# A change to a kernel

A Trainium2 kernel in raw Bass. Each change is traced through the code before it is run; then its result is given, and at the end why.

## The inputs

From the reference program:

~~~python
D_MODEL = 1024
BATCH = 1
SEQ = 1024
DEPTH = 1
HEAD_DIM = 64
SWA_Q_HEADS = 8
SWA_KV_HEADS = 2
SWA_WINDOW = 128
DIL_HEADS = 4
DIL_PAIRS = ((128, 1), (512, 4), (2048, 16))
MEM_HEADS = 4
MEM_LEN = 256
BLOCK = 128
ROPE_THETA = 10000.0
LN_EPS = 1e-5
RMS_EPS = 1e-6
DEEPNORM_ALPHA = (2 * DEPTH) ** 0.25
DEEPNORM_BETA = (8 * DEPTH) ** -0.25
W_A = SWA_Q_HEADS * HEAD_DIM
W_KV_A = SWA_KV_HEADS * HEAD_DIM
W_B = DIL_HEADS * HEAD_DIM
W_C = MEM_HEADS * HEAD_DIM
D_MIX = W_A + W_B + W_C
IN_SPLITS = (W_A, W_KV_A, W_KV_A, W_B, W_B, W_B, W_C, D_MIX)
D_IN = sum(IN_SPLITS)
kernel_name = "hymba_swa_sink_dilated_mem_deepnorm"
_drawn_inputs = setup_inputs
def setup_inputs(seed: int = 0) -> dict:
    key = jax.random.key(seed)
    ks = jax.random.split(key, 10)
    x = jax.random.normal(ks[0], (BATCH, SEQ, D_MODEL), jnp.float32)
    mem = jax.random.normal(ks[1], (BATCH, MEM_LEN, D_MODEL), jnp.float32)
    w_in = jax.random.normal(ks[2], (DEPTH, D_MODEL, D_IN), jnp.float32) * D_MODEL ** -0.5
    b_in = 0.02 * jax.random.normal(ks[3], (DEPTH, D_IN), jnp.float32)
    w_mem = jax.random.normal(ks[4], (DEPTH, D_MODEL, 2 * W_C), jnp.float32) * D_MODEL ** -0.5
    attn_sinks = 0.5 * jax.random.normal(ks[5], (DEPTH, SWA_Q_HEADS), jnp.float32)
    g_branch = 1.0 + 0.05 * jax.random.normal(ks[6], (DEPTH, D_MIX), jnp.float32)
    w_out = (jax.random.normal(ks[7], (DEPTH, D_MIX, D_MODEL), jnp.float32)
             * D_MIX ** -0.5 * DEEPNORM_BETA)
    ln_gain = 1.0 + 0.05 * jax.random.normal(ks[8], (DEPTH, D_MODEL), jnp.float32)
    ln_bias = 0.02 * jax.random.normal(ks[9], (DEPTH, D_MODEL), jnp.float32)
    return {"x": x, "mem": mem, "w_in": w_in, "b_in": b_in, "w_mem": w_mem,
            "attn_sinks": attn_sinks, "g_branch": g_branch, "w_out": w_out,
            "ln_gain": ln_gain, "ln_bias": ln_bias}
def setup_inputs(seed=0):
    import zlib
    import numpy as np
    out = dict(_drawn_inputs(seed))
    spreads = {}
    factors = {'attn_sinks': 8.0, 'g_branch': 3.866, 'ln_bias': 2.858}
    for name, (base, spread) in spreads.items():
        noise = np.random.default_rng([zlib.crc32(name.encode()), seed]).standard_normal(out[name].shape)
        drawn = base * np.exp(spread * noise) if base else spread * noise
        out[name] = __import__('jax').numpy.asarray(drawn.astype(out[name].dtype))
    for name, factor in factors.items():
        out[name] = (out[name] * factor).astype(out[name].dtype)
    return out
~~~

## The kernel

This version passes the check below. Parts that the changes do not touch are left out, as marked.

~~~python
from contextlib import ExitStack
import numpy as np
import concourse.bass as bass
from concourse import mybir
F32 = mybir.dt.float32
F32R = mybir.dt.float32r
ALU = mybir.AluOpType
ACT = mybir.ActivationFunctionType
AX = mybir.AxisListType
P = 128
SEQ = 1024
DM = 1024
MEM = 256
NB = SEQ // P
NBM = MEM // P
KT = DM // P
HD = 64
HA, GA = 8, 2
# ... lines 19 to 22 left out
DEPTH = 1
ALPHA = float((2 * DEPTH) ** 0.25)
# ... lines 25 to 28 left out
C = 256
HALF = 512
W_A, W_KV, W_B, W_C = HA * HD, GA * HD, HB * HD, HC * HD
# ... lines 32 to 37 left out
FT = (W_A + W_B + W_C) // P
# ... lines 39 to 43 left out
def units():
# ... lines 45 to 48 left out
        b = [("b", i, j, 1, i + 1) for j in range(HB)]
        c = [("c", i, 2 * j, 2, NBM) for j in range(HC // 2)]
        out += [a[0], b[0], a[1], b[1], a[2], b[2], a[3], b[3], c[0], c[1]]
# ... lines 52 to 66 stand in the diff
        return [(0, C * (heads - 1) + nk * P)]
    return [(c, min(c + HALF, nk * P)) for c in range(0, nk * P, HALF)]
def prob_tiles(u):
    kind, i, _, heads, nk = UNITS[u]
    if kind == "b":
        return [(0, t, t * P) for t in range(nk)]
    first = i + 1 - nk if kind == "a" else 0
    return [(hh, first + t, hh * C + t * P) for hh in range(heads) for t in range(nk)]
class Plan:
    def __init__(self):
# ... lines 77 to 81 left out
        self.key_jobs = [n for n, (c, _) in enumerate(self.jobs)
                         if self.chunks[c][0] in ("mk", "kva", "kb")]
        self.steps = [("rows", 0), ("rows", 1), ("rows", 2)]
        for n in range(len(self.jobs)):
# ... lines 86 to 88 left out
            if n - 1 in self.key_jobs:
                self.steps.append(("keys", self.key_jobs.index(n - 1)))
        wide, narrow = [], []
        for what, n in self.steps:
            if what == "rows":
# ... lines 94 to 100 stand in the diff
            if v < len(UNITS):
                narrow.append(("q", v))
            if 0 <= v - 1 < len(UNITS):
                wide += [("scores", v - 1, c) for c in range(len(key_chunks(v - 1)))]
            if 0 <= v - 2 < len(UNITS):
                for c in range(-(-len(prob_tiles(v - 2)) // 4)):
# ... lines 107 to 118 stand in the diff
          ident_d, rope_d, mask_a_d, mask_b_d, out):
    plan = Plan()
    jobs, kinds = plan.jobs, plan.chunks
    n_jobs, n_units = len(jobs), len(UNITS)
    with ExitStack() as ctx:
        def sem(name):
# ... lines 125 to 150 stand in the diff
        top = -(-nc.sbuf_base // 32) * 32
        def at(name, shape, dt, offset):
            return nc.alloc_sbuf_tensor_at(name, shape, dt, offset=offset)
        class Region:
            def __init__(self, size):
# ... lines 156 to 162 left out
        x_hi = at("x_hi", [P, KT, SEQ], F32R, r_x.base)
        x_lo = at("x_lo", [P, KT, SEQ], F32R, lo_half)
        wo_hi = at("wo_hi", [P, FT, DM], F32R, r_x.base)
        wo_raw = at("wo_raw", [P, FT, DM], F32, lo_half)
# ... lines 167 to 180 left out
        zt = at("zt", [P, FT, SEQ], F32, r_z.base)
# ... lines 182 to 187 left out
        gate = [r_s.base + s * 2 * nbytes(KT, P) for s in range(2)]
        g_hi = [at(f"g_hi{s}", [P, KT, P], F32R, o) for s, o in enumerate(gate)]
        g_raw = [at(f"g_raw{s}", [P, KT, P], F32, o + nbytes(KT, P)) for s, o in enumerate(gate)]
        g_lo = [at(f"g_lo{s}", [P, KT, P], F32R, o + nbytes(KT, P)) for s, o in enumerate(gate)]
        gain = at("gain", [P, DM], F32, r_s.base)
        bias = at("bias", [P, DM], F32, r_s.base + nbytes(DM))
        res = [at(f"res{s}", [P, DM], F32, r_s.base + (2 + s) * nbytes(DM)) for s in range(2)]
# ... lines 195 to 209 left out
        gate_e = [at(f"gate_e{s}", [P, HALF], F32, Region(nbytes(HALF)).base) for s in range(2)]
# ... lines 211 to 217 left out
        z_bias, neg_z_bias = small("z_bias", FT), small("neg_z_bias", FT)
# ... lines 219 to 226 left out
        square_out = at("square_out", [P, DM], mybir.dt.bfloat16, Region(2 * DM).base)
        stats, moments = small("stats", 2, 2, 6), small("moments", 2, 2)
        ln_log, ln_rstd, ln_shift = small("ln_log", 2), small("ln_rstd", 2), small("ln_shift", 2)
# ... lines 230 to 237 stand in the diff
            n = turns[key]
            return n, ring[n % len(ring)]
        def slot_of(c):
            return (c + 2) % 3
        def heads_view(ap, n):
            return ap.rearrange("p (h d) -> p h d", h=n)
# ... lines 244 to 247 left out
        def v_tile(u, t, hh):
            kind, _, h0, _, _ = UNITS[u]
# ... lines 250 to 254 left out
        def q_cols(u, hh):
            kind, _, h0, _, _ = UNITS[u]
# ... lines 257 to 268 left out
        block = ctx.enter_context(nc.Block())
        @block.sync
        def _(sp):
            def load_rows(r):
                if r >= 2:
                    sp.wait_ge(narrow_full, plan.narrow["rows", r - 2, 1] + 1)
                src = mem[0, r * P:(r + 1) * P, :] if r < NBM else \
                    x[0, (r - NBM) * P:(r - NBM + 1) * P, :]
                sp.dma_start(rows[r % 2][:, :], src).then_inc(rows_in[r % 2], 16)
            def load_chunk(c):
                if c >= 3:
                    sp.wait_ge(wide_full, plan.wide["job", plan.last_job[c - 3]] + 1)
                _, of_mem, col, _ = kinds[c]
                src = (w_mem if of_mem else w_in)[0, :, col:col + C]
                src = src.rearrange("(k p) n -> p k n", p=P)
                for h in range(2):
                    k = slice(h * KT // 2, (h + 1) * KT // 2)
                    sp.dma_start(w_raw[slot_of(c)][:, k, :], src[:, k, :])\
                      .then_inc(chunk_in[slot_of(c)][h], 16)
            def load_gate(f):
# ... lines 289 to 295 stand in the diff
            load_rows(0)
            sp.dma_start(ident[:, :], ident_d).then_inc(ident_in, 16)
            load_chunk(0)
# ... lines 299 to 303 left out
            sp.dma_start(b_row[:, :], b_in[0, 0:QKV].partition_broadcast(P)).then_inc(bias_in, 16)
            load_rows(4)
            sp.dma_start(rope[:, :, :], rope_d.rearrange("(b p) d -> p b d", p=P)).then_inc(rope_in, 16)
# ... lines 307 to 311 left out
            with nc.allow_non_contiguous_dma(reason="one value per partition"):
                sp.dma_start(z_bias[:, :], b_in[0, COL_Z:].rearrange("(f p) -> p f", p=P))\
                  .then_inc(gate_cols_in, 16)
                sp.dma_start(g_col[:, :], g_branch[0].rearrange("(f p) -> p f", p=P))\
                  .then_inc(gate_cols_in, 16)
            sp.dma_start(sink_row[:, :], sinks[0].partition_broadcast(P)).then_inc(sinks_in, 16)
            sp.dma_start(mask_a[:, :], mask_a_d).then_inc(masks_in, 16)
            sp.dma_start(mask_b[:, :], mask_b_d).then_inc(masks_in, 16)
            for c in range(4, len(kinds)):
# ... lines 321 to 328 stand in the diff
                if i >= 2:
                    sp.wait_ge(stored[i % 2], 16 * (i // 2))
                sp.dma_start(res[i % 2][:, :], x[0, i * P:(i + 1) * P, :]).then_inc(res_in[i % 2], 16)
            load_residual(0)
            load_residual(1)
            for i in range(NB):
                sp.wait_ge(finished, i + 1)
                sp.dma_start(out[0, i * P:(i + 1) * P, :], res[i % 2][:, :]).then_inc(stored[i % 2], 16)
                if i + 2 < NB:
                    load_residual(i + 2)
            for s in range(2):
# ... lines 340 to 352 stand in the diff
                    n, bank = bank_of(narrow, plan.narrow, ("rows", r, h))
                    if n >= 2:
                        pe.wait_ge(narrow_read[n % 2], n // 2)
# ... lines 356 to 359 left out
            def project(n):
# ... lines 361 to 363 left out
                pe.wait_ge(narrow_read[split % 2], split // 2 + 1)
                _, bank = bank_of(wide, plan.wide, ("job", n))
# ... lines 366 to 368 left out
                cols = slice(i * P, (i + 1) * P)
                for h in range(2):
                    pe.wait_ge(chunk_rounded, 2 * c + h + 1)
                    pe.wait_ge(chunk_split, 2 * c + h + 1)
                    for k in range(h * KT // 2, (h + 1) * KT // 2):
                        dst = bank[:, 0:C]
                        pe.matmul(dst, t_hi[:, k, cols], w_hi[s][:, k, :], start=(k == 0), stop=False)
                        pe.matmul(dst, t_hi[:, k, cols], w_lo[s][:, k, :], start=False, stop=False)
                        mm = pe.matmul(dst, t_lo[:, k, cols], w_hi[s][:, k, :], start=False, stop=(k == KT - 1))
                mm.then_inc(wide_full, 1)
            def transpose_keys(k):
                _, heads = key_dst(k)
                if k < NBM:
                    pe.wait_ge(h_read, plan.key_jobs[k] + 1)
# ... lines 383 to 385 left out
                if n >= 2:
                    pe.wait_ge(narrow_read[n % 2], n // 2)
                for h in range(heads):
                    twice = keys2[k % 2][:, h, :, :].rearrange("p a d -> p (a d)")
                    t = pe.transpose(bank[:, h * P:(h + 1) * P], twice, ident[:, :])
                t.then_inc(narrow_full, 1)
# ... lines 392 to 411 stand in the diff
                if n >= 2:
                    pe.wait_ge(narrow_read[n % 2], n // 2)
                pe.wait_ge(q_twice, u + 1)
                for hh in range(heads):
                    twice = q2[u % 2][:, hh, :, :].rearrange("p a d -> p (a d)")
                    t = pe.transpose(bank[:, hh * P:(hh + 1) * P], twice, ident[:, :])
                t.then_inc(narrow_full, 1)
            def score(u):
# ... lines 420 to 432 stand in the diff
                            dst = bank[:, hh * C:hh * C + nk * P]
                            keys = k_a[:, h // (HA // GA), (i + 1 - nk) * P:(i + 1) * P]
                        elif kind == "b":
                            dst, keys = bank[:, 0:hi - lo], k_b[:, h, lo:hi]
                        else:
                            dst, keys = bank[:, hh * C:(hh + 1) * C], k_c[:, h, :]
                        pe.matmul(dst, q_hi[u % 2][:, hh * P:(hh + 1) * P], keys, start=True, stop=False)
                        mm = pe.matmul(dst, q_lo[u % 2][:, hh * P:(hh + 1) * P], keys, start=False, stop=True)
                    mm.then_inc(wide_full, 1)
            def transpose_probs(u):
                pe.wait_ge(probs_ready, u + 1)
                tiles = prob_tiles(u)
                for c, _ in plan.pt_chunks(u):
                    n, bank = bank_of(narrow, plan.narrow, ("probs", u, c))
                    if n >= 2:
                        pe.wait_ge(narrow_read[n % 2], n // 2)
                    for j, (_, _, col) in enumerate(tiles[4 * c:4 * c + 4]):
                        t = pe.transpose(bank[:, j * P:(j + 1) * P], prob[u % 2][:, col:col + P], ident[:, :])
                    t.then_inc(narrow_full, 1)
            def times_v(u):
                heads = UNITS[u][3]
# ... lines 454 to 467 stand in the diff
            def transpose_y(i):
                pe.wait_ge(o_scaled, i + 1)
                for h in range(2):
                    n, bank = bank_of(narrow, plan.narrow, ("y", i, h))
                    if n >= 2:
                        pe.wait_ge(narrow_read[n % 2], n // 2)
                    for j in range(4):
# ... lines 475 to 514 stand in the diff
            def chunk_hi(c):
                s = slot_of(c)
                for h in range(2):
                    act.wait_ge(chunk_in[s][h], 16 * (c // 3 + 1))
                    k = slice(h * KT // 2, (h + 1) * KT // 2)
                    act.activation(w_hi[s][:, k, :], w_raw[s][:, k, :], ACT.Copy).then_inc(chunk_rounded, 1)
            def rows_hi(r):
                for h in range(2):
                    act.wait_ge(narrow_full, plan.narrow["rows", r, h] + 1)
                    _, bank = bank_of(narrow, plan.narrow, ("rows", r, h))
                    dst, i = (mem_hi, r) if r < NBM else (x_hi, r - NBM)
# ... lines 526 to 528 left out
            def keys_hi(k):
                dst, heads = key_dst(k)
                act.wait_ge(narrow_full, plan.narrow["keys", k] + 1)
                _, bank = bank_of(narrow, plan.narrow, ("keys", k))
                act.activation(dst, bank[:, 0:heads * P].rearrange("p (h t) -> p h t", h=heads), ACT.Copy)\
                   .then_inc(keys_rounded, 1)
            def gate_hi(f):
                act.wait_ge(gate_in[f % 2], 16 * (f // 2 + 1))
                act.activation(g_hi[f % 2][:, :, :], g_raw[f % 2][:, :, :], ACT.Copy).then_inc(gate_rounded, 1)
# ... lines 538 to 541 left out
            for what, n in plan.steps:
# ... lines 543 to 546 left out
                else:
                    for c, job in split_at.items():
                        if job == n:
                            chunk_hi(c)
                    if n == n_jobs - 4:
# ... lines 552 to 569 stand in the diff
                _, bank = bank_of(narrow, plan.narrow, ("q", u))
                if u >= 2:
                    act.wait_ge(wide_full, scores_turn(u - 2) + 1)
                act.activation(q_hi[u % 2][:, 0:heads * P], bank[:, 0:heads * P], ACT.Copy, scale=SCALE)\
                   .then_inc(q_rounded, 1)
            def unit_exp(u):
                kind, _, _, heads, nk = UNITS[u]
                s, r = u % 2, u % 4
                act.wait_ge(neg_max, u + 1)
                if kind == "c":
                    _, bank = bank_of(wide, plan.wide, ("scores", u, 0))
                    if u >= 2:
                        act.wait_ge(narrow_full, probs_turn(u - 2) + 1)
                if u >= 4:
                    act.wait_ge(o_done, u - 3)
                for hh in range(heads):
                    cols = slice(hh * C, hh * C + nk * P)
                    src = bank[:, cols] if kind == "c" else prob[s][:, cols]
                    e = act.activation(prob[s][:, cols], src, ACT.Exp, bias=nb[:, r, hh:hh + 1],
                                       accum_out=den[:, r, hh:hh + 1])
                e.then_inc(probs_ready, 1)
                if kind == "a":
                    act.wait_ge(sink_gap_ready, a_index[u] + 1)
                    act.activation(gap_exp[:, r, :], gap[:, r, :], ACT.Exp).then_inc(sink_exp_ready, 1)
            def unit_pt(u):
                for c, w in plan.pt_chunks(u):
                    if w % 2 == 0:
                        act.wait_ge(narrow_full, plan.narrow["probs", u, c] + 1)
                        n, bank = bank_of(narrow, plan.narrow, ("probs", u, c))
                        if w >= 4:
                            act.wait_ge(pv_done, plan.pt_unit[w - 4] + 1)
                        size = P * len(prob_tiles(u)[4 * c:4 * c + 4])
                        act.activation(prob_t[w % 4][:, 0:size], bank[:, 0:size], ACT.Copy).then_inc(narrow_read[n % 2], 1)
            def block_rms(i):
                act.wait_ge(o_done, UB * (i + 1))
                for j, (lo, n) in enumerate(((0, W_A), (W_A, W_B), (W_A + W_B, W_C))):
                    sqr = act.activation(square_out[:, lo:lo + n], qo[:, i, lo:lo + n], ACT.Square, scale=float(n) ** -0.5,
                                         accum_out=sq[:, i % 2, j:j + 1])
                sqr.then_inc(squares, 1)
                act.wait_ge(squares, i + 1)
# ... lines 610 to 638 stand in the diff
                    act.activation(ln_log[:, s:s + 1], moments[:, s, 1:2], ACT.Ln, bias=LN_EPS).then_inc(ln_logged, 1)
# ... lines 640 to 646 stand in the diff
                    act.activation(res[s][:, :], res[s][:, :], ACT.Identity, bias=ln_shift[:, s:s + 1],
                                   scale=ln_rstd[:, s:s + 1]).then_inc(normed, 1)
        @block.vector
        def _(dve):
            def rows_lo(r):
                for h in range(2):
# ... lines 653 to 655 left out
                    ks, cols = slice(4 * h, 4 * h + 4), slice(i * P, (i + 1) * P)
                    dve.tensor_tensor(lo[:, ks, cols], bank[:, :].rearrange("p (k t) -> p k t", k=4),
                                      f32(hi[:, ks, cols]), ALU.subtract).then_inc(narrow_read[n % 2], 1)
            def keys_lo(k):
                dst, heads = key_dst(k)
# ... lines 661 to 665 left out
            def finish_job(n):
# ... lines 667 to 690 left out
                if kind in ("kva", "kb", "q"):
# ... lines 692 to 701 left out
                    half = HD // 2
# ... lines 703 to 707 left out
                    if k is not None:
                        shape = [P, nh, 2, HD]
                        dve.tensor_tensor(keys2[k % 2][:, 0:nh, :, :], r3.unsqueeze(2).to_broadcast(shape),
                                          s3.unsqueeze(2).to_broadcast(shape), ALU.add).then_inc(keys_rotated, 1)
# ... lines 712 to 714 left out
            for what, n in plan.steps:
                {"rows": rows_lo, "job": finish_job, "keys": keys_lo}[what](n)
            dve.wait_ge(gate_cols_in, 32)
# ... lines 718 to 734 stand in the diff
                n, bank = bank_of(narrow, plan.narrow, ("q", u))
                if u >= 2:
                    dve.wait_ge(wide_full, scores_turn(u - 2) + 1)
                dve.scalar_tensor_tensor(q_lo[u % 2][:, 0:heads * P], bank[:, 0:heads * P], SCALE,
                                         f32(q_hi[u % 2][:, 0:heads * P]), ALU.mult, ALU.subtract)\
                   .then_inc(narrow_read[n % 2], 1)
            def unit_max(u):
                kind, i, h0, heads, nk = UNITS[u]
# ... lines 743 to 745 left out
                if kind == "c":
                    dve.wait_ge(wide_full, plan.wide["scores", u, 0] + 1)
                    _, bank = bank_of(wide, plan.wide, ("scores", u, 0))
# ... lines 749 to 753 left out
                for c, (lo, hi) in enumerate(key_chunks(u)):
                    dve.wait_ge(wide_full, plan.wide["scores", u, c] + 1)
                    _, bank = bank_of(wide, plan.wide, ("scores", u, c))
# ... lines 757 to 778 left out
            def unit_pt(u):
                for c, w in plan.pt_chunks(u):
                    if w % 2 == 1:
                        dve.wait_ge(narrow_full, plan.narrow["probs", u, c] + 1)
                        n, bank = bank_of(narrow, plan.narrow, ("probs", u, c))
                        if w >= 4:
                            dve.wait_ge(pv_done, plan.pt_unit[w - 4] + 1)
                        size = P * len(prob_tiles(u)[4 * c:4 * c + 4])
                        dve.tensor_copy(prob_t[w % 4][:, 0:size], bank[:, 0:size]).then_inc(narrow_read[n % 2], 1)
            def unit_out(u):
                kind, i, _, heads, _ = UNITS[u]
                r = u % 4
                dve.wait_ge(probs_ready, u + 1)
                total = den
                if kind == "a":
                    dve.wait_ge(sink_exp_ready, a_index[u] + 1)
                    dve.tensor_tensor(den_all[:, r, :], den[:, r, :], gap_exp[:, r, :], ALU.add)\
                       .then_inc(den_sum, 1)
                    dve.wait_ge(den_sum, a_index[u] + 1)
                    total = den_all
                dve.reciprocal(rden[:, r, 0:heads], total[:, r, 0:heads]).then_inc(den_rcp, 1)
                dve.wait_ge(den_rcp, u + 1)
# ... lines 801 to 841 stand in the diff
                        n, bank = bank_of(narrow, plan.narrow, ("y", i, h))
# ... lines 843 to 849 stand in the diff
                    for h in range(2):
                        bs = dve.bn_stats(stats[:, s, h, :], res[s][:, h * HALF:(h + 1) * HALF])
# ... lines 852 to 858 stand in the diff
                    dve.scalar_tensor_tensor(ln_shift[:, s:s + 1], moments[:, s, 0:1], -1.0, ln_rstd[:, s:s + 1],
                                             ALU.mult, ALU.mult).then_inc(ln_shift_ready, 1)
        @block.gpsimd
        def _(pool):
            for c in range(len(kinds)):
                s = slot_of(c)
                for h in range(2):
                    pool.wait_ge(chunk_rounded, 2 * c + h + 1)
# ... lines 867 to 876 stand in the diff
                    pool.wait_ge(narrow_full, plan.narrow["q", u - 2] + 1)
                q = heads_view(qo[:, i, q_cols(u, 0):q_cols(u, 0) + heads * HD], heads)
                pool.tensor_copy(q2[u % 2][:, 0:heads, :, :], q.unsqueeze(2).to_broadcast([P, heads, 2, HD]))\
                    .then_inc(q_twice, 1)
            pool.wait_ge(q_rotated, 3 * NB)
            pool.wait_ge(h_read, n_jobs)
            unit_q_twice(0)
# ... lines 884 to 896 stand in the diff
                        pool.wait_ge(ln_in, 32)
                    pool.wait_ge(normed, i + 1)
                    pool.tensor_tensor(res[s][:, :], res[s][:, :], gain[:, :], ALU.mult).then_inc(gained, 1)
                    pool.wait_ge(gained, i + 1)
                    pool.tensor_tensor(res[s][:, :], res[s][:, :], bias[:, :], ALU.add).then_inc(finished, 1)
# ... lines 902 to 930 left out
~~~

## The check

Each version is built for the chip and then run in the instruction-level simulator with its race detector on. The run must end, and the outputs must be finite and agree with the reference within bounds. A version can fail by a data race, a semaphore race, a deadlock, NaN or inf, wrong values, a read of memory that it has not written, or a refusal by the build. The simulator fills memory that was never written with NaN and refuses most reads of bytes that still belong to an earlier tile.

## Change 1, to the kernel above

~~~diff
--- before.py
+++ after.py
@@ -52,15 +52,24 @@
     return out
 UNITS = units()
 UB = len(UNITS) // NB
-AT_RMS, AT_SCALE, AT_Y, AT_YSPLIT, AT_OUT = UB + 3, UB + 4, UB + 5, UB + 6, UB + 7
-AT_RES0, AT_RES1 = AT_OUT + 5, AT_OUT + 10
-AT_STATS, AT_NORM = AT_OUT + 11, AT_OUT + 12
-ITERATIONS = UB * (NB - 1) + AT_NORM + 1
-WO_FIRST = 5
-PIECES = 10
-def block_at(v, at):
-    i, r = divmod(v - at, UB)
-    return i if r == 0 and 0 <= i < NB else None
+GATE_ITERATIONS = 2
+GATES = 2 * FT
+WO_FIRST = GATE_ITERATIONS * GATES + 2
+OUT_ITERATIONS = [6] * (NB - 3) + [9, 6, 1]
+OUT_AT = [WO_FIRST + 4]
+for block in range(1, NB):
+    OUT_AT.append(max(OUT_AT[-1] + OUT_ITERATIONS[block - 1], UB * (block + 1) + 7))
+RMS_AT = [v - 4 for v in OUT_AT]
+SCALE_AT = [v - 3 for v in OUT_AT]
+Y_AT = [v - 2 for v in OUT_AT]
+YSPLIT_AT = [v - 1 for v in OUT_AT]
+RES_AT = [[v + -(-n // 2) for v, n in zip(OUT_AT, OUT_ITERATIONS)],
+          [v + n for v, n in zip(OUT_AT, OUT_ITERATIONS)]]
+STATS_AT = RES_AT[1]
+NORM_AT = [v + 1 for v in STATS_AT]
+ITERATIONS = NORM_AT[-1] + 1
+def block_at(v, stage_at):
+    return stage_at.index(v) if v in stage_at else None
 def key_chunks(u):
     kind, _, _, heads, nk = UNITS[u]
     if kind != "b":
@@ -94,7 +103,6 @@
                 narrow += [("rows", n, h) for h in range(2)]
             else:
                 (narrow if what == "keys" else wide).append((what, n))
-        wide += [("gate", n) for n in range(2 * FT)]
         self.pt_unit = []
         self.pt = {}
         for v in range(ITERATIONS):
@@ -107,12 +115,12 @@
                     self.pt[v - 2, c] = len(self.pt_unit)
                     self.pt_unit.append(v - 2)
                     narrow.append(("probs", v - 2, c))
-            if block_at(v, AT_Y) is not None:
-                narrow += [("y", block_at(v, AT_Y), h) for h in range(2)]
+            if block_at(v, Y_AT) is not None:
+                narrow += [("y", block_at(v, Y_AT), h) for h in range(2)]
         self.wide = {key: n for n, key in enumerate(wide)}
         self.narrow = {key: n for n, key in enumerate(narrow)}
         for n, key in enumerate(wide):
-            assert key[0] != "scores" or wide[n - 3][0] == "gate" or wide[n - 3][1] <= key[1] - 2
+            assert key[0] != "scores" or wide[n - 3][0] == "job" or wide[n - 3][1] <= key[1] - 2
     def pt_chunks(self, u):
         return [(c, self.pt[u, c]) for c in range(-(-len(prob_tiles(u)) // 4))]
 def layer(nc, x, mem, w_in, b_in, w_mem, sinks, g_branch, w_out, ln_gain, ln_bias,
@@ -125,26 +133,27 @@
             return ctx.enter_context(nc.semaphore(name))
         ident_in, bias_in, rope_in = sem("ident_in"), sem("bias_in"), sem("rope_in")
         gate_cols_in, sinks_in, masks_in = sem("gate_cols_in"), sem("sinks_in"), sem("masks_in")
-        wo_in, ln_in = sem("wo_in"), sem("ln_in")
+        wo_in, ln_in = [sem(f"wo_in{k}") for k in range(FT)], sem("ln_in")
         rows_in = [sem(f"rows_in{s}") for s in range(2)]
         chunk_in = [[sem(f"chunk_in{s}{h}") for h in range(2)] for s in range(3)]
         gate_in = [sem(f"gate_in{s}") for s in range(2)]
         res_in = [sem(f"res_in{s}") for s in range(2)]
         stored = [sem(f"stored{s}") for s in range(2)]
         wide_full, narrow_full = sem("wide_full"), sem("narrow_full")
+        gate_full, out_full = sem("gate_full"), sem("out_full")
         narrow_read = [sem(f"narrow_read{b}") for b in range(2)]
         rows_rounded, chunk_rounded, chunk_split = sem("rows_rounded"), sem("chunk_rounded"), sem("chunk_split")
         gate_rounded, gate_split, h_read = sem("gate_rounded"), sem("gate_split"), sem("h_read")
         rope_parts, keys_rotated, q_rotated = sem("rope_parts"), sem("keys_rotated"), sem("q_rotated")
         keys_rounded, negated, gate_exp = sem("keys_rounded"), sem("negated"), sem("gate_exp")
-        gate_plus_one, gate_inverted, gate_done = sem("gate_plus_one"), sem("gate_inverted"), sem("gate_done")
+        gate_logged, gate_sigmoid, gate_done = sem("gate_logged"), sem("gate_sigmoid"), sem("gate_done")
         q_twice, q_rounded, row_max = sem("q_twice"), sem("q_rounded"), sem("row_max")
         neg_max, sink_gap_ready, sink_exp_ready = sem("neg_max"), sem("sink_gap_ready"), sem("sink_exp_ready")
         probs_ready, pv_done, den_sum = sem("probs_ready"), sem("pv_done"), sem("den_sum")
         den_rcp, o_done = sem("den_rcp"), sem("o_done")
         squares, rms_logged, rms_ready = sem("squares"), sem("rms_logged"), sem("rms_ready")
         o_scaled, y_rounded, y_split = sem("o_scaled"), sem("y_rounded"), sem("y_split")
-        wo_rounded, wo_split, out_full = sem("wo_rounded"), sem("wo_split"), sem("out_full")
+        wo_rounded, wo_split = sem("wo_rounded"), sem("wo_split")
         res_sum, ln_part, ln_stats = sem("res_sum"), sem("ln_part"), sem("ln_stats")
         ln_logged, ln_rstd_ready, ln_shift_ready = sem("ln_logged"), sem("ln_rstd_ready"), sem("ln_shift_ready")
         normed, gained, finished = sem("normed"), sem("gained"), sem("finished")
@@ -230,8 +239,9 @@
         assert top <= nc.sbuf_usable_end, top
         wide = [ctx.enter_context(nc.psum_tensor(f"wide{b}", [P, HALF], F32)) for b in range(3)]
         narrow = [ctx.enter_context(nc.psum_tensor(f"narrow{b}", [P, HALF], F32)) for b in range(2)]
-        o_ps = [ctx.enter_context(nc.psum_tensor(f"o_ps{b}", [P, HALF], F32)) for b in range(2)]
-        out_ps = ctx.enter_context(nc.psum_tensor("out_ps", [P, HALF], F32))
+        long_ps = [ctx.enter_context(nc.psum_tensor(f"long_ps{b}", [P, HALF], F32)) for b in range(2)]
+        o_bank = ctx.enter_context(nc.psum_tensor("o_bank", [P, HALF], F32))
+        o_ps = [o_bank[:, s * 2 * HD:(s + 1) * 2 * HD] for s in range(4)]
         def f32(ap):
             return ap.bitcast(F32)
         def bank_of(ring, turns, key):
@@ -289,7 +299,7 @@
                 if f < 2:
                     sp.wait_ge(wide_full, plan.wide["job", plan.last_job[6]] + 1)
                 else:
-                    sp.wait_ge(wide_full, plan.wide["gate", 2 * (f - 2) + 1] + 1)
+                    sp.wait_ge(gate_full, 2 * (f - 2) + 2)
                 src = w_in[0, :, COL_Z + f * P:COL_Z + (f + 1) * P]
                 sp.dma_start(g_raw[f % 2][:, :, :], src.rearrange("(k p) n -> p k n", p=P))\
                   .then_inc(gate_in[f % 2], 16)
@@ -321,8 +331,9 @@
                 load_chunk(c)
             for f in range(FT):
                 load_gate(f)
-            sp.wait_ge(wide_full, plan.wide["gate", 2 * FT - 1] + 1)
-            sp.dma_start(wo_raw[:, :, :], w_out[0].rearrange("(k p) n -> p k n", p=P)).then_inc(wo_in, 16)
+            sp.wait_ge(gate_full, GATES)
+            for k in range(FT):
+                sp.dma_start(wo_raw[:, k, :], w_out[0, k * P:(k + 1) * P, :]).then_inc(wo_in[k], 16)
             sp.dma_start(gain[:, :], ln_gain[0].partition_broadcast(P)).then_inc(ln_in, 16)
             sp.dma_start(bias[:, :], ln_bias[0].partition_broadcast(P)).then_inc(ln_in, 16)
             def load_residual(i):
@@ -340,13 +351,6 @@
                 sp.wait_ge(stored[s], 16 * (NB // 2))
         @block.tensor
         def _(pe):
-            def three_passes(dst, pairs):
-                last = len(pairs) - 1
-                for n, (s_hi, s_lo, m_hi, m_lo) in enumerate(pairs):
-                    pe.matmul(dst, s_hi, m_hi, start=(n == 0), stop=False)
-                    pe.matmul(dst, s_hi, m_lo, start=False, stop=False)
-                    mm = pe.matmul(dst, s_lo, m_hi, start=False, stop=(n == last))
-                return mm
             def transpose_rows(r):
                 pe.wait_ge(rows_in[r % 2], 16 * (r // 2 + 1))
                 for h in range(2):
@@ -392,20 +396,24 @@
             pe.wait_ge(ident_in, 16)
             for what, n in plan.steps:
                 {"rows": transpose_rows, "job": project, "keys": transpose_keys}[what](n)
-            for f in range(FT):
-                pe.wait_ge(gate_rounded, f + 1)
-                pe.wait_ge(gate_split, f + 1)
-                for h in range(2):
-                    n = 2 * f + h
-                    _, bank = bank_of(wide, plan.wide, ("gate", n))
-                    if n < 3:
-                        pe.wait_ge(h_read, n_jobs + n - 2)
-                    else:
-                        pe.wait_ge(gate_done, n - 2)
-                    cols = slice(h * HALF, (h + 1) * HALF)
-                    three_passes(bank[:, :], [(g_hi[f % 2][:, k, :], g_lo[f % 2][:, k, :], x_hi[:, k, cols],
-                                               x_lo[:, k, cols]) for k in range(KT)])\
-                        .then_inc(wide_full, 1)
+            def gate_products(v, part):
+                n, step = divmod(v, GATE_ITERATIONS)
+                f, h = divmod(n, 2)
+                shares = 2 * GATE_ITERATIONS
+                share = 2 * step + part
+                if share == 0:
+                    pe.wait_ge(gate_rounded, f + 1)
+                    pe.wait_ge(gate_split, f + 1)
+                    if n >= 2:
+                        pe.wait_ge(gate_done, n - 1)
+                cols = slice(h * HALF, (h + 1) * HALF)
+                dst = long_ps[n % 2][:, :]
+                for k in range(share * KT // shares, (share + 1) * KT // shares):
+                    pe.matmul(dst, g_hi[f % 2][:, k, :], x_hi[:, k, cols], start=(k == 0), stop=False)
+                    pe.matmul(dst, g_hi[f % 2][:, k, :], x_lo[:, k, cols], start=False, stop=False)
+                    mm = pe.matmul(dst, g_lo[f % 2][:, k, :], x_hi[:, k, cols], start=False, stop=(k == KT - 1))
+                if share == shares - 1:
+                    mm.then_inc(gate_full, 1)
             def transpose_q(u):
                 heads = UNITS[u][3]
                 n, bank = bank_of(narrow, plan.narrow, ("q", u))
@@ -420,13 +428,14 @@
                 kind, i, h0, heads, nk = UNITS[u]
                 split = plan.narrow["q", u]
                 pe.wait_ge(narrow_read[split % 2], split // 2 + 1)
+                if u == 0:
+                    pe.wait_ge(h_read, n_jobs)
+                    last = plan.narrow["keys", len(plan.key_jobs) - 1]
+                    pe.wait_ge(narrow_read[last % 2], last // 2 + 1)
                 if u >= 2:
                     pe.wait_ge(probs_ready, u - 1)
                 for c, (lo, hi) in enumerate(key_chunks(u)):
-                    n, bank = bank_of(wide, plan.wide, ("scores", u, c))
-                    since = n - plan.wide["scores", 0, 0]
-                    if since < 3:
-                        pe.wait_ge(gate_done, 2 * FT + since - 2)
+                    _, bank = bank_of(wide, plan.wide, ("scores", u, c))
                     for hh in range(heads):
                         h = h0 + hh
                         if kind == "a":
@@ -454,14 +463,14 @@
                 for c, _ in plan.pt_chunks(u):
                     n = plan.narrow["probs", u, c]
                     pe.wait_ge(narrow_read[n % 2], n // 2 + 1)
-                if u >= 2:
-                    pe.wait_ge(o_done, u - 1)
+                if u >= 4:
+                    pe.wait_ge(o_done, u - 3)
                 tiles = prob_tiles(u)
                 for hh in range(heads):
                     mine = [(n, t) for n, (h, t, _) in enumerate(tiles) if h == hh]
                     for n, t in mine:
                         w = plan.pt[u, n // 4] % 4
-                        mm = pe.matmul(o_ps[u % 2][:, hh * HD:(hh + 1) * HD],
+                        mm = pe.matmul(o_ps[u % 4][:, hh * HD:(hh + 1) * HD],
                                        prob_t[w][:, (n % 4) * P:(n % 4 + 1) * P], v_tile(u, t, hh),
                                        start=(n == mine[0][0]), stop=(n == mine[-1][0]))
                 mm.then_inc(pv_done, 1)
@@ -475,40 +484,44 @@
                         f = 4 * h + j
                         t = pe.transpose(bank[:, j * P:(j + 1) * P], qo[:, i, f * P:(f + 1) * P], ident[:, :])
                     t.then_inc(narrow_full, 1)
-            def project_out(i, piece):
-                half, p = divmod(piece, PIECES // 2)
+            def out_products(i, share, shares):
                 passes = [(y_hi[:, i, k, :], wo_hi, k) for k in range(FT)] + \
                          [(y_hi[:, i, k, :], wo_lo, k) for k in range(FT)] + \
                          [(y_lo[:, k, i * P:(i + 1) * P], wo_hi, k) for k in range(FT)]
-                if p == 0:
-                    pe.wait_ge(y_split, i + 1)
-                    pe.wait_ge(wo_split, FT)
-                    if 2 * i + half:
-                        pe.wait_ge(res_sum, 2 * i + half)
-                size = -(-len(passes) // (PIECES // 2))
-                for n in range(p * size, min((p + 1) * size, len(passes))):
-                    y, w, k = passes[n]
-                    mm = pe.matmul(out_ps[:, :], y, w[:, k, half * HALF:(half + 1) * HALF],
-                                   start=(n == 0), stop=(n == len(passes) - 1))
-                if p == PIECES // 2 - 1:
-                    mm.then_inc(out_full, 1)
-            pe.wait_ge(h_read, n_jobs)
-            last = plan.narrow["keys", len(plan.key_jobs) - 1]
-            pe.wait_ge(narrow_read[last % 2], last // 2 + 1)
+                total = 2 * len(passes)
+                for n in range(share * total // shares, (share + 1) * total // shares):
+                    half, p = divmod(n, len(passes))
+                    if n == 0:
+                        pe.wait_ge(y_split, i + 1)
+                        pe.wait_ge(wo_split, FT)
+                    if p == 0 and i == 0:
+                        pe.wait_ge(gate_done, GATES - 1 + half)
+                    if p == 0 and i > 0:
+                        pe.wait_ge(res_sum, 2 * i + half - 1)
+                    y, w, k = passes[p]
+                    mm = pe.matmul(long_ps[half][:, :], y, w[:, k, half * HALF:(half + 1) * HALF],
+                                   start=(p == 0), stop=(p == len(passes) - 1))
+                    if p == len(passes) - 1:
+                        mm.then_inc(out_full, 1)
+            def filler(v, part):
+                if v < GATE_ITERATIONS * GATES:
+                    gate_products(v, part)
+                for i in range(NB):
+                    if OUT_AT[i] <= v < OUT_AT[i] + OUT_ITERATIONS[i]:
+                        out_products(i, 2 * (v - OUT_AT[i]) + part, 2 * OUT_ITERATIONS[i])
             for v in range(ITERATIONS):
+                if 0 <= v - 1 < n_units:
+                    score(v - 1)
+                filler(v, 0)
                 if v < n_units:
                     transpose_q(v)
-                if 0 <= v - 1 < n_units:
-                    score(v - 1)
                 if 0 <= v - 2 < n_units:
                     transpose_probs(v - 2)
+                filler(v, 1)
                 if 0 <= v - 3 < n_units:
                     times_v(v - 3)
-                if block_at(v, AT_Y) is not None:
-                    transpose_y(block_at(v, AT_Y))
-                for p in range(PIECES):
-                    if block_at(v, AT_OUT + p) is not None:
-                        project_out(block_at(v, AT_OUT + p), p)
+                if block_at(v, Y_AT) is not None:
+                    transpose_y(block_at(v, Y_AT))
         @block.scalar
         def _(act):
             nc.scalar.preload_act_table_set("natural_log_exp_and_others")
@@ -552,18 +565,17 @@
                         gate_hi(0)
                     if n == n_jobs - 3:
                         gate_hi(1)
-            act.wait_ge(negated, 2)
-            for f in range(FT):
-                for h in range(2):
-                    n = 2 * f + h
-                    act.wait_ge(wide_full, plan.wide["gate", n] + 1)
-                    _, bank = bank_of(wide, plan.wide, ("gate", n))
-                    if n >= 2:
-                        act.wait_ge(gate_done, n - 1)
-                    act.activation(gate_e[n % 2][:, :], bank[:, :], ACT.Exp, bias=neg_z_bias[:, f:f + 1], scale=-1.0)\
-                       .then_inc(gate_exp, 1)
-                if f + 2 < FT:
-                    gate_hi(f + 2)
+            def half_sigmoid(n):
+                e = gate_e[n % 2][:, :]
+                if n >= 2:
+                    act.wait_ge(gate_done, n - 1)
+                act.wait_ge(gate_full, n + 1)
+                act.activation(e, long_ps[n % 2][:, :], ACT.Exp, bias=neg_z_bias[:, n // 2:n // 2 + 1], scale=-1.0)\
+                   .then_inc(gate_exp, 1)
+                act.wait_ge(gate_exp, n + 1)
+                act.activation(e, e, ACT.Ln, bias=1.0).then_inc(gate_logged, 1)
+                act.wait_ge(gate_logged, n + 1)
+                act.activation(e, e, ACT.Exp, scale=-1.0).then_inc(gate_sigmoid, 1)
             def unit_q_hi(u):
                 heads = UNITS[u][3]
                 act.wait_ge(narrow_full, plan.narrow["q", u] + 1)
@@ -610,29 +622,34 @@
                 act.activation(rms_log[:, i % 2, :], sq[:, i % 2, :], ACT.Ln, bias=RMS_EPS).then_inc(rms_logged, 1)
                 act.wait_ge(rms_logged, i + 1)
                 act.activation(rms[:, i % 2, :], rms_log[:, i % 2, :], ACT.Exp, scale=-0.5).then_inc(rms_ready, 1)
+            act.wait_ge(negated, 2)
             for v in range(ITERATIONS):
+                if 0 <= v - 1 < n_units:
+                    unit_exp(v - 1)
                 if v < n_units:
                     unit_q_hi(v)
-                if 0 <= v - 1 < n_units:
-                    unit_exp(v - 1)
                 if 0 <= v - 2 < n_units:
                     unit_pt(v - 2)
+                if v % GATE_ITERATIONS == GATE_ITERATIONS - 1 and v < GATE_ITERATIONS * GATES:
+                    half_sigmoid(v // GATE_ITERATIONS)
+                f, since = divmod(v, 2 * GATE_ITERATIONS)
+                if since == GATE_ITERATIONS and 1 <= f < FT - 1:
+                    gate_hi(f + 1)
                 if 0 <= v - WO_FIRST < FT:
                     k = v - WO_FIRST
-                    if k == 0:
-                        act.wait_ge(wo_in, 16)
-                        act.wait_ge(gate_cols_in, 32)
+                    act.wait_ge(gate_cols_in, 32)
+                    act.wait_ge(wo_in[k], 16)
                     act.activation(wo_hi[:, k, :], wo_raw[:, k, :], ACT.Copy, scale=g_col[:, k:k + 1])\
                        .then_inc(wo_rounded, 1)
-                i = block_at(v, AT_RMS)
+                i = block_at(v, RMS_AT)
                 if i is not None:
                     block_rms(i)
-                i = block_at(v, AT_YSPLIT)
+                i = block_at(v, YSPLIT_AT)
                 if i is not None:
                     n = plan.narrow["y", i, 1]
                     act.wait_ge(narrow_read[n % 2], n // 2 + 1)
                     act.activation(y_hi[:, i, :, :], zt[:, :, i * P:(i + 1) * P], ACT.Copy).then_inc(y_rounded, 1)
-                i = block_at(v, AT_STATS)
+                i = block_at(v, STATS_AT)
                 if i is not None:
                     s = i % 2
                     act.wait_ge(ln_stats, i + 1)
@@ -640,7 +657,7 @@
                     act.wait_ge(ln_logged, i + 1)
                     act.activation(ln_rstd[:, s:s + 1], ln_log[:, s:s + 1], ACT.Exp, scale=-0.5)\
                        .then_inc(ln_rstd_ready, 1)
-                i = block_at(v, AT_NORM)
+                i = block_at(v, NORM_AT)
                 if i is not None:
                     s = i % 2
                     act.wait_ge(ln_shift_ready, i + 1)
@@ -718,17 +735,11 @@
             dve.wait_ge(sinks_in, 16)
             dve.tensor_scalar(neg_z_bias[:, :], z_bias[:, :], -1.0, None, ALU.mult).then_inc(negated, 1)
             dve.tensor_scalar(neg_sink[:, :], sink_row[:, :], -1.0, None, ALU.mult).then_inc(negated, 1)
-            for n in range(2 * FT):
+            def half_silu(n):
                 f, h = divmod(n, 2)
-                _, bank = bank_of(wide, plan.wide, ("gate", n))
-                e = gate_e[n % 2]
-                dve.wait_ge(gate_exp, n + 1)
-                dve.tensor_scalar(e[:, :], e[:, :], 1.0, None, ALU.add).then_inc(gate_plus_one, 1)
-                dve.wait_ge(gate_plus_one, n + 1)
-                dve.reciprocal(e[:, :], e[:, :]).then_inc(gate_inverted, 1)
-                dve.wait_ge(gate_inverted, n + 1)
-                dve.scalar_tensor_tensor(zt[:, f, h * HALF:(h + 1) * HALF], bank[:, :], z_bias[:, f:f + 1], e[:, :],
-                                         ALU.add, ALU.mult).then_inc(gate_done, 1)
+                dve.wait_ge(gate_sigmoid, n + 1)
+                dve.scalar_tensor_tensor(zt[:, f, h * HALF:(h + 1) * HALF], long_ps[n % 2][:, :], z_bias[:, f:f + 1],
+                                         gate_e[n % 2][:, :], ALU.add, ALU.mult).then_inc(gate_done, 1)
             def unit_q_lo(u):
                 heads = UNITS[u][3]
                 dve.wait_ge(q_rounded, u + 1)
@@ -801,41 +812,43 @@
                 dve.wait_ge(pv_done, u + 1)
                 col = q_cols(u, 0)
                 dve.tensor_tensor(heads_view(qo[:, i, col:col + heads * HD], heads),
-                                  heads_view(o_ps[u % 2][:, 0:heads * HD], heads),
+                                  heads_view(o_ps[u % 4][:, 0:heads * HD], heads),
                                   rden[:, r, 0:heads].unsqueeze(2).to_broadcast([P, heads, HD]), ALU.mult)\
                    .then_inc(o_done, 1)
             dve.wait_ge(negated, 2)
             dve.wait_ge(masks_in, 32)
             for v in range(ITERATIONS):
-                for at_res, half in ((AT_RES0, 0), (AT_RES1, 1)):
-                    i = block_at(v, at_res)
+                if v % GATE_ITERATIONS == 0 and 0 < v <= GATE_ITERATIONS * GATES:
+                    half_silu(v // GATE_ITERATIONS - 1)
+                if 0 <= v - 1 < n_units:
+                    unit_max(v - 1)
+                if v < n_units:
+                    unit_q_lo(v)
+                if 0 <= v - 2 < n_units:
+                    unit_pt(v - 2)
+                if 0 <= v - 3 < n_units:
+                    unit_out(v - 3)
+                for half in range(2):
+                    i = block_at(v, RES_AT[half])
                     if i is not None:
                         cols = slice(half * HALF, (half + 1) * HALF)
                         dve.wait_ge(res_in[i % 2], 16 * (i // 2 + 1))
                         dve.wait_ge(out_full, 2 * i + half + 1)
-                        dve.scalar_tensor_tensor(res[i % 2][:, cols], res[i % 2][:, cols], ALPHA, out_ps[:, :],
+                        dve.scalar_tensor_tensor(res[i % 2][:, cols], res[i % 2][:, cols], ALPHA, long_ps[half][:, :],
                                                  ALU.mult, ALU.add).then_inc(res_sum, 1)
-                if v < n_units:
-                    unit_q_lo(v)
-                if 0 <= v - 1 < n_units:
-                    unit_max(v - 1)
-                if 0 <= v - 2 < n_units:
-                    unit_pt(v - 2)
-                if 0 <= v - 3 < n_units:
-                    unit_out(v - 3)
                 if 0 <= v - WO_FIRST < FT:
                     k = v - WO_FIRST
                     dve.wait_ge(wo_rounded, k + 1)
                     dve.scalar_tensor_tensor(wo_lo[:, k, :], wo_raw[:, k, :], g_col[:, k:k + 1], f32(wo_hi[:, k, :]),
                                              ALU.mult, ALU.subtract).then_inc(wo_split, 1)
-                i = block_at(v, AT_SCALE)
+                i = block_at(v, SCALE_AT)
                 if i is not None:
                     dve.wait_ge(rms_ready, i + 1)
                     for j, (lo, n) in enumerate(((0, W_A), (W_A, W_B), (W_A + W_B, W_C))):
                         ts = dve.tensor_scalar(qo[:, i, lo:lo + n], qo[:, i, lo:lo + n], rms[:, i % 2, j:j + 1], None,
                                                ALU.mult)
                     ts.then_inc(o_scaled, 1)
-                i = block_at(v, AT_Y)
+                i = block_at(v, Y_AT)
                 if i is not None:
                     for h in range(2):
                         dve.wait_ge(narrow_full, plan.narrow["y", i, h] + 1)
@@ -843,7 +856,7 @@
                         z = zt[:, 4 * h:4 * h + 4, i * P:(i + 1) * P]
                         dve.tensor_tensor(z, bank[:, :].rearrange("p (f t) -> p f t", f=4), z, ALU.mult)\
                            .then_inc(narrow_read[n % 2], 1)
-                i = block_at(v, AT_STATS)
+                i = block_at(v, STATS_AT)
                 if i is not None:
                     s = i % 2
                     dve.wait_ge(res_sum, 2 * i + 2)
@@ -852,7 +865,7 @@
                     bs.then_inc(ln_part, 1)
                     dve.wait_ge(ln_part, i + 1)
                     dve.bn_aggr(moments[:, s, :], stats[:, s, :, :]).then_inc(ln_stats, 1)
-                i = block_at(v, AT_NORM)
+                i = block_at(v, NORM_AT)
                 if i is not None:
                     s = i % 2
                     dve.wait_ge(ln_rstd_ready, i + 1)
@@ -867,10 +880,12 @@
                     k = slice(h * KT // 2, (h + 1) * KT // 2)
                     pool.tensor_tensor(w_lo[s][:, k, :], w_raw[s][:, k, :], f32(w_hi[s][:, k, :]), ALU.subtract)\
                         .then_inc(chunk_split, 1)
-            for f in range(FT):
+            def gate_lo(f):
                 pool.wait_ge(gate_rounded, f + 1)
                 pool.tensor_tensor(g_lo[f % 2][:, :, :], g_raw[f % 2][:, :, :], f32(g_hi[f % 2][:, :, :]),
                                    ALU.subtract).then_inc(gate_split, 1)
+            gate_lo(0)
+            gate_lo(1)
             def unit_q_twice(u):
                 _, i, _, heads, _ = UNITS[u]
                 if u >= 2:
@@ -884,13 +899,16 @@
             for v in range(ITERATIONS):
                 if v + 1 < n_units:
                     unit_q_twice(v + 1)
-                i = block_at(v, AT_YSPLIT)
+                f, since = divmod(v, 2 * GATE_ITERATIONS)
+                if since == GATE_ITERATIONS and 1 <= f < FT - 1:
+                    gate_lo(f + 1)
+                i = block_at(v, YSPLIT_AT)
                 if i is not None:
                     pool.wait_ge(y_rounded, i + 1)
                     cols = slice(i * P, (i + 1) * P)
                     pool.tensor_tensor(y_lo[:, :, cols], zt[:, :, cols], f32(y_hi[:, i, :, :]), ALU.subtract)\
                         .then_inc(y_split, 1)
-                i = block_at(v, AT_NORM)
+                i = block_at(v, NORM_AT)
                 if i is not None:
                     s = i % 2
                     if i == 0:
~~~

### Trace

1. Hunks in order.
- Module constants: per-block lists replace `AT_*`; `block_at` takes a list.
- Plan: the "gate" turns leave the `wide` ring; y turns use `Y_AT`; the ring assertion names "job".
- Semaphores: eight `wo_in`, plus `gate_full`, `gate_logged`, `gate_sigmoid`.
- PSUM: `long_ps` takes two banks; four `o_ps` slices of 128 columns share `o_bank`.
- SP: `load_gate` and the `w_out` load wait on `gate_full`; eight loads replace one.
- PE: gate products and output projection become `filler` shares; `score` moves first; `times_v` uses `u % 4`.
- ACT: `half_sigmoid` (Exp, Ln, Exp); `gate_hi` moves into the loop.
- DVE: `half_silu`, new order, residual from `long_ps[half]`.
- Pool: `gate_lo` moves into the loop.

2. The numbers. UB = 10 and NB = 8, so there are 80 units. FT = 8, so GATES = 16, gate iterations are v = 0..31, and `WO_FIRST` = 2·16 + 2 = 34. `OUT_AT` = 38, 44, 50, 56, 62, 68, 77, 87. `RES_AT[0]` = 41, 47, 53, 59, 65, 73, 80, 88. `RES_AT[1]` = 44, 50, 56, 62, 68, 77, 83, 88. The last `NORM_AT` is 89, so ITERATIONS = 90. `RMS_AT[7]` = 83, and unit 79 comes out at v = 82, so block 7 is complete before its rms.

3. PSUM space: 3 wide + 2 narrow + 2 long + 1 o bank = 8 banks, which is exactly the eight that exist. A slice of `o_ps` is 2·64 = 128 fp32 columns, and four make 512. The space fits.

4. Does the wide ring still hold? The first three score turns follow jobs; `score(0)` waits `h_read, n_jobs`, which covers them. In late blocks a "b" unit has two chunks: for its second chunk, n-3 is the last chunk of unit u-2, covered by `pe.wait_ge(probs_ready, u - 1)`. The assertion holds there too.

5. Gate trips. n = 0: PE at v = 0 and 1 runs shares 0..3 of two k each, start at k = 0, stop at k = 7, then `gate_full` 1. ACT at v = 1 waits `gate_full` 1, then writes `gate_e[0]` three times, each step waited. DVE at v = 2 waits `gate_sigmoid` 1. n = 2: PE at v = 4 waits `gate_done` 1, which DVE gives at v = 2. n = 15: PE v = 30 and 31, sigmoid v = 31, silu v = 32. `long_ps` and `gate_e` reuse are both ordered by `gate_done`.

6. Gate operand reload. `load_gate(2)` waits `gate_full` 2 (n = 1, v = 3); `gate_hi(2)` runs at v = 6 and PE needs it at v = 8. The last, `gate_hi(7)`, runs at v = 26 and is needed at v = 28. `g_lo` shares bytes with `g_raw`, and the reload comes after both products of that f. No stall here.

7. `w_out` load: SP waits `gate_full` 16, after which no matmul reads `x_hi` or `x_lo`, so `wo_raw` and `wo_hi` may take their place. ACT waits `wo_in[k]` at 16, one semaphore per DMA. These eight loads are well ordered.

8. When are the `w_out` pieces split? ACT and DVE both run `if 0 <= v - WO_FIRST < FT` with k = v - 34: k = 0 at v = 34, k = 3 at v = 37, k = 4 at v = 38, k = 7 at v = 41. Each DVE piece gives one `wo_split`. After DVE iteration 37 the count is 4, and 8 is reached only in DVE iteration 41.

9. When does PE need them? `out_products(0, 0, 12)` runs in `filler(38, 0)`. Its first product has n = 0, so it executes `pe.wait_ge(y_split, i + 1)` and `pe.wait_ge(wo_split, FT)`, that is `wo_split` >= 8, at v = 38. `y_split` 1 comes from Pool at v = 37, so that wait passes. The question is whether DVE can reach v = 41 while PE stands in v = 38.

10. PE in iteration 38 has issued `score(37)` and stands before `transpose_q(38)`. DVE in iteration 38 passes `unit_max(37)`, then `unit_q_lo(38)` waits `q_rounded` >= 39. ACT's `unit_q_hi(38)` supplies that only after `act.wait_ge(narrow_full, plan.narrow["q", u] + 1)`, whose increment is on the last transpose of `transpose_q(38)`. That transpose sits behind the PE wait. DVE's piece k = 4 comes after `unit_q_lo` in the same iteration, so `wo_split` stays at 4.

11. Is there another way out? `if v < n_units` holds (38 < 80), so both q steps run. Waits are in program order on each engine's stream, and the only increment of `wo_split` is that DVE line. ACT likewise stands in `unit_q_hi(38)`. The cycle is PE (wo_split) → DVE (q_rounded) → ACT (narrow_full) → PE. In the old numbers pieces ran at v = 5..12 and the projection at v = 17, so the wait had slack. The cycle holds on every schedule.

12. Remaining: `o_bank`. PE's `times_v(u)` now waits only `o_done` >= u - 3, while DVE's `unit_out(u-1)` reads another slice of the same bank. In DVE order `unit_pt(u)` precedes `unit_out(u-1)`, so the `narrow_read` waits of `times_v(u)` do not cover that read. The `narrow_read` wait on `q(u+3)`, which would cover it, arises only when unit u+1 has two probability chunks; with one chunk, and no y turns in iteration u+2, nothing orders the pair. The Trainium skill's PSUM page says that a TensorE write and a VectorE read in one bank and quadrant at once collide, even at disjoint columns. This is a possible conflict, dependent on the engines drifting within about an iteration: DVE reaches that read at v = u+2 and PE writes at the end of v = u+3, after the filler matmuls.

13. Accumulation in `o_bank`: each head's group closes before the next start, so clearing the bank's bits loses no partial sum.

14. Projection reuse after block 0: half 0 of block i waits `res_sum` 2i-1 and half 1 waits 2i, matching `RES_AT`. For block 7, with two shares at v = 87, both halves finish before v = 88. Nothing is wrong with these counts.

15. Weighing. The `wo_split` cycle at v = 38 is certain: PE asks for eight pieces when only four can have been split. The `o_bank` overlap could show earlier in time, but only if PE's write and DVE's read are judged to be unordered or actually meet. The certain fault ranks first, so the forecast is that the run stops with PE, ACT and DVE waiting on each other in iteration 38.

Verdict before the run: it deadlocks (chance of passing: 3 in 100).

### Result

The version failed with a data race.

~~~text
PsumBankConflict: PSUM bank conflict (core 0): DVE READ(o_bank) and the earlier PE WRITE(o_bank) both use PSUM bank 7, partitions 0-31, and nothing orders them: the earlier instruction is PE instruction #1664 and engine DVE is only synchronized with PE instructions through #1645.
Prior Instruction I-2364 :  PE Matmult wait:S[narrow_read1]>=22 out=[dt.float32@o_bank_set+128:[[512, 128], [1, 64]]] in=[dt.float32@v_b_64_set:[[2048, 128], [1, 64]], dt.float32@prob_t1_105_set:[[512, 128], [1, 128]]] start_tensor_calc=True stop_tensor_calc=True tile_size=(128, 128) tile_position=(0, 0)  update:S[pv_done]++1
Current Instruction I-6566 : DVE TensorTensor wait:S[pv_done]>=1 out=[dt.float32@qo_54_set:[[8192, 128], [1, 128]]] in=[dt.float32@o_bank_set:[[512, 128], [1, 128]], dt.float32@rden_122_set:[[8, 128], [1, 2], [0, 64]]] op=AluOpType.mult  update:S[o_done]++1
~~~

## Trying a fix

Step 12 found it: DVE's `o_bank` read for unit 0 (`pv_done` >= 1) is unordered with PE #1664, unit 1's write at `o_bank`+128; DVE reaches only #1645. `times_v(u)` must wait `o_done` >= u. Steps 8 to 10 name the hidden deadlock; `OUT_AT[0]` must be 42.

~~~diff
--- before.py
+++ after.py
@@ -57,5 +57,5 @@
 WO_FIRST = GATE_ITERATIONS * GATES + 2
 OUT_ITERATIONS = [6] * (NB - 3) + [9, 6, 1]
-OUT_AT = [WO_FIRST + 4]
+OUT_AT = [WO_FIRST + FT]
 for block in range(1, NB):
     OUT_AT.append(max(OUT_AT[-1] + OUT_ITERATIONS[block - 1], UB * (block + 1) + 7))
@@ -464,6 +464,6 @@
                     n = plan.narrow["probs", u, c]
                     pe.wait_ge(narrow_read[n % 2], n // 2 + 1)
-                if u >= 4:
-                    pe.wait_ge(o_done, u - 3)
+                if u >= 1:
+                    pe.wait_ge(o_done, u)
                 tiles = prob_tiles(u)
                 for hh in range(heads):
~~~

Reads through unit u-1 now precede unit u's writes, and DVE supplies `o_done` u at v = u+2, before PE's v = u+3. `wo_split` reaches 8 at v = 41, before the first projection at 42. `OUT_AT` becomes 42, 48, 54, 60, 66, 72, 81, 87, so `ITERATIONS` stays 90. The residual counts still line up. Left-out buffer overlaps, now used under interleaved phases, are the main remaining risk. Chance of passing: 82 in 100.

The patched version passed the check.

The run confirms that both edits together pass; neither ran alone, so the deadlock edit is not proven. Nothing was run on a chip. The patch cures the race and gives up the overlap of one unit's value products with the preceding unit's `o_bank` read, though the four slots stay. "`OUT_AT[0]` must be 42" is too strong: with one piece per iteration 42 is the earliest; a later start or faster splitting would also do.

## Why change 1 failed

The deciding rule is bank and partitions, not address: the Trainium skill's PSUM page states it for disjoint columns too. The starting kernel's `o_ps[u % 2]` put neighbouring units in separate banks, so waiting two units back sufficed.

The second fault's rule: a wait must not stand, in its engine's stream, before work that its own increment needs. In the starting kernel the pieces were split well before the projection.

On a chip (not run), overlap would raise `PSUM_COLLISION` and may corrupt the read; without overlap in time no harm follows.

The trace in hindsight. Step 12 found this very pair, but called it "a possible conflict, dependent on the engines drifting", and step 15 ranked it below the deadlock. What was left unchecked is that the detector needs only a missing order, and that the pair falls in PE iteration 4, long before iteration 38. Step 12's own condition decided it: at block 0 unit 2 has two heads with one key tile each, hence one probability chunk, and so no wait on `q(4)`'s read.

The deadlock of steps 8 to 11 follows from the printed code but was never seen in a run, since the race stopped the failing version first. The patched version does not have it: DVE gives the eighth `wo_split` in iteration 41, and PE first waits for it in iteration 42.

To carry over. When PSUM slots share a bank and a group of 32 partitions, check that any two accesses to them by different engines are ordered, one way or the other, even where they use different slots. Rank an unordered pair by the iteration where it first occurs.
